# A change to a kernel

A Trainium2 kernel in Tile for eight cores. Each change is traced through the code before it is run; then its result is given, and at the end why.

## The inputs

From the reference program:

~~~python
D_MODEL = 2048
BATCH = 1
SEQ = 256
DEPTH = 2
N_MIXERS = 2
N_CONF = (DEPTH + 1) // 2
N_MAMBA = DEPTH // 2
CONF_KERNEL = 31
D_FF = 4 * D_MODEL
MB_EXPAND = 2
D_INNER = MB_EXPAND * D_MODEL
MB_HEADDIM = 64
MB_HEADS = D_INNER // MB_HEADDIM
MB_GROUPS = 8
MB_HPG = MB_HEADS // MB_GROUPS
MB_STATE = 128
MB_CONV = 4
MB_CHUNK = 128
MB_CONV_CH = D_INNER + 2 * MB_GROUPS * MB_STATE
MB_IN_COLS = 2 * D_INNER + 2 * MB_GROUPS * MB_STATE + MB_HEADS
EPS = 1e-6
kernel_name = "hybrid_conformer_conv_mamba2_ssd_adaln"
_drawn_inputs = setup_float32
def setup_float32(seed: int = 0) -> dict:
    key = jax.random.key(0)
    ks = jax.random.split(key, 32)
    f32 = jnp.float32
    def nrm(k, shape, scale):
        return jax.random.normal(k, shape, f32) * scale
    dt0 = jnp.exp(jax.random.uniform(ks[20], (N_MAMBA, MB_HEADS), f32, np.log(1e-3), np.log(1e-1)))
    dt_bias = dt0 + jnp.log(-jnp.expm1(-dt0))
    a_log = jnp.log(jax.random.uniform(ks[21], (N_MAMBA, MB_HEADS), f32, 1.0, 16.0))
    return {
        "x": nrm(ks[0], (BATCH, SEQ, D_MODEL), 1.0),
        "c": nrm(ks[1], (BATCH, D_MODEL), 1.0),
        "w_mod": nrm(ks[2], (DEPTH, D_MODEL, 6 * D_MODEL), 0.5 * D_MODEL ** -0.5),
        "b_mod": nrm(ks[3], (DEPTH, 6 * D_MODEL), 0.02),
        "norm_mix_g": 1.0 + nrm(ks[4], (DEPTH, D_MODEL), 0.02),
        "norm_mlp_g": 1.0 + nrm(ks[5], (DEPTH, D_MODEL), 0.02),
        "final_norm_g": 1.0 + nrm(ks[6], (D_MODEL,), 0.02),
        "cf_w_pw1": nrm(ks[7], (N_CONF, D_MODEL, 2 * D_MODEL), D_MODEL ** -0.5),
        "cf_b_pw1": nrm(ks[8], (N_CONF, 2 * D_MODEL), 0.02),
        "cf_w_dw": nrm(ks[9], (N_CONF, CONF_KERNEL, D_MODEL), CONF_KERNEL ** -0.5),
        "cf_b_dw": nrm(ks[10], (N_CONF, D_MODEL), 0.02),
        "cf_ln_g": 1.0 + nrm(ks[11], (N_CONF, D_MODEL), 0.02),
        "cf_ln_b": nrm(ks[12], (N_CONF, D_MODEL), 0.02),
        "cf_w_pw2": nrm(ks[13], (N_CONF, D_MODEL, D_MODEL), D_MODEL ** -0.5),
        "cf_b_pw2": nrm(ks[14], (N_CONF, D_MODEL), 0.02),
        "mb_w_in": nrm(ks[15], (N_MAMBA, D_MODEL, MB_IN_COLS), D_MODEL ** -0.5),
        "mb_conv_w": nrm(ks[16], (N_MAMBA, MB_CONV, MB_CONV_CH), MB_CONV ** -0.5),
        "mb_conv_b": nrm(ks[17], (N_MAMBA, MB_CONV_CH), 0.02),
        "mb_dt_bias": dt_bias,
        "mb_a_log": a_log,
        "mb_d": 1.0 + nrm(ks[18], (N_MAMBA, MB_HEADS), 0.02),
        "mb_norm_g": 1.0 + nrm(ks[19], (N_MAMBA, D_INNER), 0.02),
        "mb_w_out": nrm(ks[22], (N_MAMBA, D_INNER, D_MODEL), D_INNER ** -0.5),
        "mlp_w1": nrm(ks[23], (DEPTH, D_MODEL, D_FF), D_MODEL ** -0.5),
        "mlp_w2": nrm(ks[24], (DEPTH, D_FF, D_MODEL), D_FF ** -0.5),
    }
def setup_float32(seed=0):
    import zlib
    import numpy as np
    out = dict(_drawn_inputs(seed))
    spreads = {}
    factors = {'norm_mix_g': 6.126,
     'norm_mlp_g': 4.384,
     'final_norm_g': 7.93,
     'cf_b_pw1': 8.0,
     'cf_b_dw': 6.936,
     'cf_ln_g': 8.0,
     'cf_ln_b': 8.0,
     'cf_b_pw2': 8.0,
     'mb_conv_b': 54.687,
     'mb_d': 64.0,
     'mb_norm_g': 64.0}
    for name, (base, spread) in spreads.items():
        noise = np.random.default_rng([zlib.crc32(name.encode()), seed]).standard_normal(out[name].shape)
        drawn = base * np.exp(spread * noise) if base else spread * noise
        out[name] = __import__('jax').numpy.asarray(drawn.astype(out[name].dtype))
    for name, factor in factors.items():
        out[name] = (out[name] * factor).astype(out[name].dtype)
    return out
def setup_inputs():
    return {k: jnp.asarray(v).astype(jnp.bfloat16) for k, v in setup_float32(0).items()}
~~~

## The kernel

This version passes the check below. Parts that the changes do not touch are left out, as marked.

~~~python
from concourse import mybir
import concourse.bass as bass
G8 = [list(range(8))]
AX = ("core_a", "core_b", "hbm")
BF = mybir.dt.bfloat16
F32 = mybir.dt.float32
I32 = mybir.dt.int32
ET = mybir.EngineType
ACT = mybir.ActivationFunctionType
ALU = mybir.AluOpType
EPS = 1e-6
KS = list(range(0, 16, 2)) + list(range(1, 16, 2))
NRING = 12
WINDOW = 7
def input_shard_spec():
    return {
        "norm_mix_g": (None, AX),
        "norm_mlp_g": (None, AX),
        "final_norm_g": (AX,),
        "cf_w_dw": (None, None, AX),
        "cf_b_dw": (None, AX),
        "cf_ln_g": (None, AX),
# ... lines 23 to 33 left out
def kernel(tc, ins, outs):
# ... lines 35 to 46 left out
    ):
        nc.allow_non_contiguous_dma(reason="small vectors").__enter__()
        def mmps(shape, dt=F32):
            return psA.tile(shape, dt, name="mm", tag="mm")
        def smps(shape, dt=F32):
            return psB.tile(shape, dt, name="sm", tag="sm")
        def spin(n):
            ps = smps([128, 128])
            for _ in range(n):
                nc.tensor.matmul(ps[:], lhsT=identb[:], rhs=identb[:], start=True, stop=True)
        wq = []
        def wdma(dst, src):
            ins_ = nc.sync.dma_start(out=dst, in_=src)
            if len(wq) >= WINDOW:
                tc.add_manual_dep(
                    ins_.ins, wq[-WINDOW].ins.name,
                    mybir.DependencyInfo(mybir.DependencyClass.Sync, mybir.DependencyReason.DATA),
                    reason="bounded weight queue",
                )
            wq.append(ins_)
        def col_chunk(src, c0, nm):
            w = ring.tile([128, 16, 256], BF, name="w", tag="w")
            v = src.rearrange("(k p) c -> p k c", p=128)
            for q in range(8):
                wdma(w[:, 2 * q:2 * q + 2, :], v[:, 2 * q:2 * q + 2, c0])
            return w
        def row_chunk(src, kt, c0, n, nm):
            w = ring.tile([128, kt, n], BF, name="w", tag="w")
            v = src.rearrange("(k p) c -> p k c", p=128)
            n_ = min(kt, 8)
            step = kt // n_
            for q in range(n_):
                wdma(w[:, q * step:(q + 1) * step, :], v[:, q * step:(q + 1) * step, c0:c0 + n])
            return w
        identb = cp.tile([128, 128], BF, name="identb")
        identf = cp.tile([128, 128], F32, name="identf")
        triu = cp.tile([128, 128], F32, name="triu")
        trilb = cp.tile([128, 128], BF, name="trilb")
        triub = cp.tile([128, 128], BF, name="triub")
        onesf = cp.tile([128, 128], F32, name="onesf")
        onesb = cp.tile([128, 1], BF, name="onesb")
        mhalf = cp.tile([128, 1], F32, name="mhalf")
        magic = cp.tile([128, 1], I32, name="magic")
        crow = cp.tile([16, 128], BF, name="crow")
        VA = cp.tile([16, 256], BF, name="VA")
        VT = cp.tile([31, 256], BF, name="VT")
        VB = cp.tile([6, 256], BF, name="VB")
        VC = cp.tile([6, 768], BF, name="VC")
        xt = wp.tile([128, 2, 2048], BF, name="xt", tag="xt")
# ... lines 96 to 107 left out
        vb = [wp.tile([128, 286], BF, name=f"vb{a}") for a in range(2)]
        for a in range(2):
            nc.vector.memset(vb[a][:, 0:30], 0.0)
        pays = [wp.tile([128, 2, 132], BF, name=f"pay{t}") for t in range(2)]
# ... lines 112 to 122 left out
        trilf = t1p.tile([128, 128], F32, name="trilf")
        nc.gpsimd.affine_select(out=trilf[:], in_=onesf[:], compare_op=ALU.is_gt, fill=0.0, base=0,
                                pattern=[[-1, 128]], channel_multiplier=1)
        def rsqrt(y, x, hook=None):
            yi = y.bitcast(I32)
            nc.vector.tensor_scalar(yi, x.bitcast(I32), 1, None, ALU.logical_shift_right)
            nc.vector.tensor_tensor(yi, magic[:], yi, ALU.subtract)
            tq = tp.tile([128, 1], F32, name="tq")
            for c3 in (3.0, 12.0):
                nc.vector.tensor_scalar(tq[:], y, y, x, ALU.mult, ALU.mult)
                nc.vector.scalar_tensor_tensor(out=y, in0=tq[:], scalar=c3, in1=y, op0=ALU.subtract, op1=ALU.mult)
                if hook and c3 == 3.0:
                    hook()
        wm = [ins["w_mod"][i] for i in range(2)]
        def mod_chunk(i, s):
            return col_chunk(wm[i], bass.ds(pid * 256 + s * 2048, 256), f"m{i}{s}")
        w_sc = mod_chunk(0, 1)
# ... lines 140 to 145 left out
        xl = wp.tile([128, 2, 256], BF, name="xl")
# ... lines 147 to 151 left out
        csg = cp.tile([16, 128], F32, name="csg")
        chl = cp.tile([16, 2, 128], BF, name="chl")
        scT = cp.tile([128, 16, 2], BF, name="scT")
# ... lines 155 to 162 left out
        def columns(V, rows, n, name):
            pt_ = smps([128, n, rows + rows % 2], BF)
            for j in range(n):
                nc.tensor.transpose(pt_[:, j, 0:rows], V[:, 128 * j:128 * j + 128], identb[0:rows, 0:rows])
            cl = cp.tile([128, n, rows], F32, name=name)
            nc.vector.tensor_copy(cl[:], pt_[:, :, 0:rows])
            return cl
        dwc = columns(VT, 31, 2, "dwc")
        diag = wp.tile([128, 62, 128], BF, name="diag", tag="diag")
# ... lines 172 to 175 left out
        def diags(n, eng):
            for _ in range(min(n, len(dq[eng]))):
                j = dq[eng].pop(0)
                sc_ = dwc[:, j % 2, j // 2:j // 2 + 1]
                if eng:
                    nc.scalar.activation(diag[:, j, :], identb[:], ACT.Copy, scale=sc_)
                else:
                    nc.vector.tensor_scalar(diag[:, j, :], identb[:], sc_, None, ALU.mult)
        mod = [cp.tile([128, 6, 2], F32, name=f"mod{i}") for i in range(2)]
        Gs = cp.tile([128, 4, 2], F32, name="Gs")
# ... lines 186 to 205 left out
        def tick():
            if side:
                side.pop(0)()
        def drain():
            while side:
                tick()
        def mod_side(i, s, w, ev=True):
            box = []
            def one(a, k):
                if not box:
                    box.append(smps([128, 2, 2]))
                    mods[i, s] = [box[0][:, b, :] for b in range(2)]
                nc.tensor.matmul(box[0][:, a, :], lhsT=w[:, k, a * 128:a * 128 + 128], rhs=scT[:, k, :],
                                 start=(k == 0), stop=(k == 15))
                if a == 1 and k == 15 and ev:
                    mod_ev(i, s)
# ... lines 222 to 224 left out
        def mod_ev(i, s):
            pss = mods[i, s]
            for a in range(2):
                nc.vector.tensor_scalar(mod[i][:, s, a:a + 1], pss[a][:, 0:1], colsA[:, a, 6 * i + s:6 * i + s + 1], pss[a][:, 1:2],
                                        ALU.add, ALU.add)
            if s in (1, 4):
                g = colsA[:, :, 12 + i] if s == 1 else colsB[:, :, i]
                nc.vector.scalar_tensor_tensor(out=Gs[:, 2 * i + (s == 4), :], in0=mod[i][:, s, :], scalar=1.0, in1=g,
                                               op0=ALU.add, op1=ALU.mult)
        mpays = [wp.tile([128, 2], F32, name=f"mpay{j}") for j in range(2)]
        malls = [wp.tile([128, 8, 2], F32, name=f"mall{j}") for j in range(2)]
        def mod_send(j, src):
            nc.vector.tensor_copy(mpays[j][:], src)
            inc = c_.remote_dma_broadcast_einops(malls[j][:], mpays[j][:], remote_sem=c_.sems[j], repeat="R p f -> S p R f")
            c_.wait_inc(c_.sems[j], inc, acquire=[malls[j][:]])
        sall = [wp.tile([128, 8, 2], F32, name=f"sall{t}") for t in range(2)]
        def opn(stream, bufs, n=1):
            with tc.collective(replica_groups=G8, shared_outs=bufs, sems=n, stream=stream) as c__:
                c__.wait_entry_barrier(synchronizes=bufs)
            return c__
        sq_junk = wp.tile([128, 2048], BF, name="sqj", tag="la0")
        u0 = wp.tile([128, 2, 16, 130], BF, name="u0", tag="u0")
        gmix = wp.tile([128, 16], F32, name="gmix")
        def x_sq(t):
            ss = tp.tile([128, 2], F32, name="ss")
            for q in range(2):
                nc.scalar.activation(sq_junk[:, 0:1024], xt[:, t, 1024 * q:1024 * q + 1024], ACT.Square, accum_out=ss[:, q:q + 1])
            return ss
        def x_rs(ss):
            rs = tp.tile([128, 1], F32, name="rs")
            nc.vector.tensor_add(rs[:], ss[:, 0:1], ss[:, 1:2])
            nc.vector.tensor_scalar(rs[:], rs[:], 1.0 / 2048, EPS, ALU.mult, ALU.add)
            nc.gpsimd.tensor_tensor(rs[:], rs[:], mhalf[:], ALU.pow)
            return rs
        def x_xn(t, rs):
            xn = wp.tile([128, 2048], BF, name=f"xn{t}", tag=f"xn{t}")
            nc.vector.tensor_scalar(xn[:], xt[:, t, :], rs[:], None, ALU.mult)
            return xn
        def x_tr(xn):
            pxs = []
            for q in range(2):
                px = mmps([128, 8, 128], BF)
                for j in range(8):
                    nc.tensor.transpose(px[:, j, :], xn[:, (8 * q + j) * 128:(8 * q + j + 1) * 128], identb[:])
                pxs.append(px)
            return pxs
        def u0_mod():
            nc.vector.tensor_copy(gmix[:].rearrange("p (r a) -> p r a", a=2), malls[0][:])
        def u0_shift():
            sh = malls[1][:]
            hi, lo = (u0[:, 0, :, j].rearrange("p (r a) -> p r a", a=2) for j in (128, 129))
            nc.vector.tensor_copy(hi, sh)
            nc.vector.tensor_sub(lo, sh, hi)
        def u0_apply(t, q, pxs):
            nc.vector.tensor_mul(u0[:, t, 8 * q:8 * q + 8, 0:128], pxs[q][:], gmix[:, 8 * q:8 * q + 8].unsqueeze(2).broadcast_to([128, 8, 128]))
# ... lines 280 to 301 left out
        la = [wp.tile([128, 8, 2, 128], BF, name=f"la{t}", tag=f"la{t}") for t in range(2)]
        c_la = [opn(f"l{t}", [la[t][:]]) for t in range(2)]
        def shift_send():
            mod_mm(0, 0, w_sh, True)
            mod_send(1, mod[0][:, 0, :])
        pvs = [[None, None], [None, None]]
        bcol = cp.tile([128, 2, 2], F32, name="bcol")
        def pw1(t, half, hook=None):
            w = wg if half else wa
            n = 130 if t == 0 and half == 1 else 128
            pvs[t][half] = mmps([128, 2, n])
            for m in range(2):
                for k in range(16):
                    nc.tensor.matmul(pvs[t][half][:, m, :], lhsT=w[:, k, m * 128:m * 128 + 128], rhs=u0[:, t, k, 0:n],
                                     start=(k == 0), stop=(k == 15))
                if hook and m == 0:
                    hook()
        pw1(0, 0, shift_send)
        gt_ = wp.tile([128, 2, 8, 2, 132], BF, name="gath", tag="xt")
        gath = [gt_[:, t] for t in range(2)]
        c_g = [opn(f"g{t}", [gath[t]]) for t in range(2)]
        recvs = []
        for t in range(2):
            rt_ = wp.tile([128, 2, 8, 128], BF, name=f"recv{t}", tag=f"xn{t}")
            recvs.append([rt_[:, a] for a in range(2)])
        c_x = [opn("x0", recvs[0], 2), None]
        dtb = cp.tile([128, 8], BF, name="dtb")
        alog = cp.tile([128, 8], BF, name="alog")
        dsk = cp.tile([128, 4], BF, name="dsk")
        fg = cp.tile([128, 256], BF, name="fg")
# ... lines 332 to 347 left out
        maskneg = cp.tile([128, 128], BF, name="maskneg")
        nc.gpsimd.tensor_scalar(maskneg[:], trilf[:], -1e30, None, ALU.mult)
        hT = [[wp.tile([128, 2, 128], F32, name=f"hT{t}_{v}", tag=f"hT{t}_{v % 2}") for v in range(4)] for t in range(2)]
        def bias_cols():
            psh = smps([128, 2, 2])
            for m in range(2):
                for k in range(16):
                    nc.tensor.matmul(psh[:, m, :], lhsT=wa[:, k, m * 128:m * 128 + 128], rhs=u0[:, 0, k, 128:130],
                                     start=(k == 0), stop=(k == 15))
            for half in (1, 0):
                for m in range(2):
                    hi, lo = ((pvs[0][1][:, m, 128:129], pvs[0][1][:, m, 129:130]) if half else (psh[:, m, 0:1], psh[:, m, 1:2]))
                    nc.vector.tensor_scalar(bcol[:, m, half:half + 1], hi, colsA[:, m, 14 + half:15 + half], lo, ALU.add, ALU.add)
        def glu(t):
            for m in range(2):
                sg = tp.tile([128, 128], F32, name="sg")
                nc.scalar.activation(sg[:], pvs[t][1][:, m, 0:128], ACT.Sigmoid, bias=bcol[:, m, 1:2])
                nc.vector.scalar_tensor_tensor(out=vb[m][:, 30 + 128 * t:158 + 128 * t], in0=pvs[t][0][:, m, 0:128],
                                               scalar=bcol[:, m, 0:1], in1=sg[:], op0=ALU.add, op1=ALU.mult)
        def x_res(t):
            ph = smps([128, 2, 128], BF)
            for a in range(2):
                nc.tensor.transpose(ph[:, a, :], xl[:, t, a * 128:(a + 1) * 128], identb[:])
            nc.scalar.copy(hT[t][0][:], ph[:])
        def rowdiag(cols_, n, scale):
            dg = tp.tile([128, n, 128], F32, name=f"dg{n}")
            for j in range(n):
                nc.vector.tensor_scalar(dg[:, j, :], identf[:], cols_[:, j:j + 1], scale, ALU.mult, ALU.mult)
            return dg
        def rowmm(dg, n):
            pb = smps([128, n, 128])
            nc.tensor.matmul(pb[:], lhsT=onesf[:], rhs=dg[:], start=True, stop=True)
            return pb
        def rowbc(cols_, n, tag, scale=1.0, pool=None):
            pb = rowmm(rowdiag(cols_, n, scale), n)
            rb = (pool or tp).tile([128, n, 128], F32, name=f"rb{n}{tag}")
            nc.vector.tensor_copy(rb[:], pb[:])
            return rb
        spay = [wp.tile([128, 2], F32, name=f"spay{t}") for t in range(2)]
        lpay = [wp.tile([128, 2, 128], BF, name=f"lpay{t}") for t in range(2)]
        ys, ybs = [], []
        for t in range(2):
            ys.append(wp.tile([128, 2, 128], F32, name=f"y{t}", tag=f"y{t}"))
            ybs.append(wp.tile([128, 2, 2, 128], BF, name=f"yb{t}", tag=f"yb{t}"))
        def dwconv_mm(t, a, hook=None):
            pc = mmps([128, 128])
            for j in range(31):
                if hook and j == 14:
                    hook()
                nc.tensor.matmul(pc[:], lhsT=diag[:, 2 * j + a, :], rhs=vb[a][:, 128 * t + j:128 * t + j + 128],
                                 start=(j == 0), stop=(j == 30))
            return pc
        def dwconv_post(t, a, pc):
            nc.vector.tensor_scalar(ys[t][:, a, :], pc[:], colsB[:, a, 2:3], None, ALU.add)
            nc.scalar.activation(ybs[t][:, 1, a], pc[:], ACT.Square, bias=colsB[:, a, 2:3])
            nc.vector.tensor_copy(ybs[t][:, 0, a], ys[t][:, a, :])
        def dwconv(t, a):
            dwconv_post(t, a, dwconv_mm(t, a))
        def ln_stats(t):
            pst = smps([128, 2])
            for q in range(2):
                for a in range(2):
                    nc.tensor.matmul(pst[:, q:q + 1], lhsT=ybs[t][:, q, a, :], rhs=onesb[:], start=(a == 0), stop=(a == 1))
            nc.vector.tensor_scalar(spay[t][:], pst[:], 1.0 / 2048, None, ALU.mult)
            inc = c_st[t].remote_dma_broadcast_einops(sall[t][:], spay[t][:], remote_sem=c_st[t].sems[0], repeat="R p f -> S p R f")
            c_st[t].wait_inc(c_st[t].sems[0], inc, acquire=[sall[t][:]])
        def ln_p1(t, hook=None):
            st = tp.tile([128, 2], F32, name="st")
            nc.vector.tensor_reduce(st[:], sall[t][:].rearrange("p r f -> p f r"), mybir.AxisListType.X, ALU.add)
            va = tp.tile([128, 1], F32, name="va")
            nc.vector.tensor_scalar(va[:], st[:, 0:1], st[:, 0:1], st[:, 1:2], ALU.mult, ALU.subtract)
            nc.vector.tensor_scalar(va[:], va[:], -1.0, EPS, ALU.mult, ALU.add)
            rr = tp.tile([128, 2], F32, name="rr")
            if hook:
                hook()
            rsqrt(rr[:, 0:1], va[:])
            nc.vector.tensor_mul(rr[:, 1:2], st[:, 0:1], rr[:, 0:1])
            return rowdiag(rr, 2, 1.0 / 16)
        def ln_p2(t, c, dg=None, rb=None):
            rb = rb or rowmm(dg, 2)
            yn = t1p.tile([128, 2, 128], F32, name="yn")
            for a in range(2):
                nc.vector.tensor_mul(yn[:, a, :], ys[t][:, a, :], rb[:, 0, :])
                nc.vector.tensor_sub(yn[:, a, :], yn[:, a, :], rb[:, 1, :])
                nc.scalar.activation(lpay[t][:, a, :], yn[:, a, :], ACT.Silu, scale=colsB[:, a, 3:4], bias=colsB[:, a, 4:5])
                inc = c.remote_dma_broadcast_einops(la[t][:, :, a, :], lpay[t][:, a, :], remote_sem=c.sems[0], repeat="R p f -> S p R f")
            c.wait_inc(c.sems[0], 2 * inc, acquire=[la[t][:]])
        def g_bc(t, a):
            c = c_g[t]
            inc = c.remote_dma_broadcast_einops(gath[t][:, :, a, :], pays[t][:, a, :], remote_sem=c.sems[0], repeat="R p f -> S p R f")
            if a:
                c.wait_inc(c.sems[0], 2 * inc, acquire=[gath[t]])
        def send_a(t, h, i, which, a):
            if a == 0:
                nc.vector.tensor_copy(pays[t][:, :, 128:129], mod[i][:, 0 if which == 0 else 3, :].unsqueeze(2))
            nc.vector.tensor_scalar(pays[t][:, a, 0:128], h[:, a, :], Gs[:, 2 * i + which, a:a + 1], None, ALU.mult)
            nc.scalar.activation(hs[t][:, a, :], h[:, a, :], ACT.Square)
            if a == 0:
                g_bc(t, 0)
        def send_b(t, c):
            pay = pays[t]
            pst = smps([128, 1])
            for a in range(2):
                nc.tensor.matmul(pst[:], lhsT=hs[t][:, a, :], rhs=onesb[:], start=(a == 0), stop=(a == 1))
            nc.vector.tensor_copy(pay[:, 1, 130:131], pst[:])
            nc.vector.tensor_sub(pay[:, 1, 131:132], pst[:], pay[:, 1, 130:131])
            g_bc(t, 1)
        hs = [wp.tile([128, 2, 128], BF, name=f"hs{t}") for t in range(2)]
        def send_h(t, h, i, which, c):
            for a in range(2):
                send_a(t, h, i, which, a)
            send_b(t, c)
        def norm_r1(t, nm):
            st = tp.tile([128, 1], F32, name="st1")
            nc.vector.tensor_reduce(st[:], gath[t][:, :, 1, 130:132], mybir.AxisListType.XY, ALU.add)
            ms = tp.tile([128, 1], F32, name="ms")
            nc.vector.tensor_scalar(ms[:], st[:], 1.0 / 2048, EPS, ALU.mult, ALU.add)
            rc = wp.tile([128, 1], F32, name=f"rc{t}_{nm}")
            rsqrt(rc[:], ms[:])
            return rc, rowdiag(rc, 1, 1.0 / 16)
        def norm_r2(t, dg):
            pb = rowmm(dg, 1)
            rb = wp.tile([128, 1, 128], F32, name=f"rb1h{t}")
            nc.vector.tensor_copy(rb[:], pb[:])
            return rb
        pb2 = cp.tile([128, 2], F32, name="pb2")
        hb = [wp.tile([128, 2, 128], F32, name=f"hb{t}") for t in range(2)]
        def pw2(t, hook=None):
            pm = [mmps([128, 128]) for m in range(2)]
            for m in range(2):
                for k in KS:
                    nc.tensor.matmul(pm[m][:], lhsT=w_pw2[:, k, m * 128:m * 128 + 128], rhs=la[t][:, k // 2, k % 2, :],
                                     start=(k == 0), stop=(k == 15))
                nc.vector.scalar_tensor_tensor(out=hT[t][1][:, m, :], in0=pm[m][:], scalar=mod[0][:, 2, m:m + 1], in1=hb[t][:, m, :],
                                               op0=ALU.mult, op1=ALU.add)
                send_a(t, hT[t][1], 0, 1, m)
            if hook:
                hook()
# ... lines 486 to 501 left out
        warm = cp.tile([1, 8], F32, name="warm")
# ... lines 503 to 510 left out
        def mk_hb(t):
            for a in range(2):
                nc.vector.tensor_scalar(hb[t][:, a, :], hT[t][0][:, a, :], pb2[:, a:a + 1], None, ALU.add)
        mk_hb(0)
        mod_ev(0, 4)
# ... lines 516 to 526 left out
        def mk_parts(t):
            pt_ = wp.tile([128, 2, 8, 128], BF, name=f"part{t}", tag=f"la{t}")
            parts[t] = [pt_[:, a] for a in range(2)]
        def evac_norm(t, ps, n, rb):
            tm = tp.tile([128, 2, 128], F32, name="tm")
            sc = tp.tile([128, 2], F32, name="shc")
            nc.vector.tensor_copy(sc[:, 0:n], ps[:, 0:n, 128])
            nc.vector.tensor_mul(tm[:, 0:n, :], ps[:, 0:n, 0:128], rb[:].broadcast_to([128, n, 128]))
            return tm, sc
        def mm_k16(ps_ap, w, m, g):
            for k in range(16):
                nc.tensor.matmul(ps_ap, lhsT=w[:, k, m * 128:m * 128 + 128], rhs=g[:, k // 2, k % 2, 0:129],
                                 start=(k == 0), stop=(k == 15))
                tick()
        hid = [wp.tile([128, 8, 128], BF, name=f"hid{t}") for t in range(2)]
        def mlp1(t, w1, nm, ev=None):
            def evac(q):
                tm, sc = evac_norm(t, pss[q], 2, rb)
                r_ = tp.tile([128, 2, 128], F32, name="rl")
                for j in range(2):
                    nc.scalar.activation(r_[:, j, :], tm[:, j, :], ACT.Relu, bias=sc[:, j:j + 1])
                nc.scalar.activation(hid[t][:, 2 * q:2 * q + 2, :], r_[:], ACT.Square)
            pss = []
            for q in range(4):
                ps = mmps([128, 2, 129])
                for j in range(2):
                    mm_k16(ps[:, j, :], w1[q], j, gath[t])
                pss.append(ps)
                if q == 0:
                    _, dg = norm_r1(t, nm)
                if q == 1:
                    rb = norm_r2(t, dg)
                    evac(0)
                if q:
                    evac(q)
                for f in (ev or {}).get(q, ()):
                    f()
        def a2a(t, a, c):
            inc = c.remote_dma_broadcast_einops(recvs[t][a], parts[t][a], remote_sem=c.sems[a], rearrange="R p S f -> S p R f")
            c.wait_inc(c.sems[a], inc, acquire=[recvs[t][a]])
        def evac_part(t, a, q, ps):
            if q == 0:
                nc.vector.tensor_copy(parts[t][a][:, 4 * q:4 * q + 4, :], ps[:])
            else:
                nc.scalar.copy(parts[t][a][:, 4 * q:4 * q + 4, :], ps[:])
        def mlp2(t, w2, c, mid=None, hook=None):
            pss = [[None, None], [None, None]]
            def mm(a, q, j, lo, hi):
                S = 4 * q + j
                if lo == 0 and j == 0:
                    pss[a][q] = mmps([128, 4, 128])
                for k in range(lo, hi):
                    c0 = (S % 2) * 256 + a * 128
                    nc.tensor.matmul(pss[a][q][:, j, :], lhsT=w2[S // 2][:, k, c0:c0 + 128], rhs=hid[t][:, k, :],
                                     start=(k == 0), stop=(k == 7))
# ... lines 582 to 596 left out
        def reduce_(t, a):
            rd = tp.tile([128, 128], F32, name=f"rd{a}")
            nc.vector.tensor_reduce(rd[:], recvs[t][a].rearrange("p r f -> p f r"), mybir.AxisListType.X, ALU.add)
            return rd
        red = {}
        def reduce_early(t, a):
            red[t, a] = reduce_(t, a)
        def residual(t, a, hin, hout, g):
            rd = red.pop((t, a), None) or reduce_(t, a)
            nc.vector.scalar_tensor_tensor(out=hout[:, a, :], in0=rd[:], scalar=g[:, a:a + 1], in1=hin[:, a, :],
                                           op0=ALU.mult, op1=ALU.add)
# ... lines 608 to 610 left out
        def send_1():
            send_b(1, c_g[1])
            c_x[1] = opn("x1", recvs[1], 2)
# ... lines 614 to 616 left out
        mk_parts(1)
        c_g[0] = opn("g0", [gath[0]])
        colsC = columns(VC, 6, 6, "colsC")
        diagm = wp.tile([128, 24, 128], BF, name="diagm", tag="u0")
        dmq = list(range(24))
        def mk_diagm():
            for j in range(6):
                k = dmq.pop(0)
                if j % 2:
                    nc.scalar.activation(diagm[:, k, :], identb[:], ACT.Copy, scale=colsC[:, k // 4, k % 4:k % 4 + 1])
                else:
                    nc.vector.tensor_scalar(diagm[:, k, :], identb[:], colsC[:, k // 4, k % 4:k % 4 + 1], None, ALU.mult)
        mlp2(0, w2, c_x[0], hook=mk_diagm)
        g20, g11 = mod[0][:, 5, :], mod[1][:, 2, :]
        def resid(t, a, v, g, i, which):
            def f():
                residual(t, a, hT[t][v], hT[t][v + 1], g)
                send_a(t, hT[t][v + 1], i, which, a)
            return f
        def send(t, x=True):
            def f():
                send_b(t, c_g[t])
                c_x[t] = opn(f"x{t}", recvs[t], 2)
            return f
        def mods_b():
            mod_side(1, 1, w_11)
            mod_side(1, 0, w_10)
            mod_side(0, 5, w_05)
        mlp1(1, w1, "0", {1: [mods_b], 3: [drain, resid(0, 0, 1, g20, 1, 0)]})
        wi = ins["mb_w_in"][0]
        wdt = cp.tile([128, 16, 8], BF, name="wdt")
        wdma(wdt[:], wi.rearrange("(k p) c -> p k c", p=128)[:, :, bass.ds(pid * 8 + 10240, 8)])
        wBC = ring.tile([128, 16, 256], BF, name="w", tag="w")
# ... lines 650 to 654 left out
        wZ = [col_chunk(wi, bass.ds(pid * 512 + 256 * q, 256), "wz") for q in range(2)]
        w_12 = mod_chunk(1, 2)
        MB = wp.tile([128, 62, 128], BF, name="MB", tag="diag")
        mbf = MB[:].rearrange("p a b -> p (a b)")
        mo = 0
        def carve(*shape):
            nonlocal mo
            n = 1
            for d in shape:
                n *= d
            v = mbf[:, mo:mo + n]
            mo += n
            if len(shape) == 2:
                return v.rearrange("p (a b) -> p a b", a=shape[0])
            return v
# ... lines 670 to 672 left out
        Abc = cp.tile([128, 8], F32, name="Abc")
        nc.scalar.activation(Abc[:], alog[:], ACT.Exp)
        dskf = cp.tile([128, 4], F32, name="dskf")
# ... lines 676 to 680 left out
        xde = wp.tile([128, 8, 64], BF, name="xde")
        dts = [wp.tile([128, 8], F32, name=f"dt{t}") for t in range(2)]
        dA = [wp.tile([128, 2, 8], BF, name=f"dA{t}") for t in range(2)]
        def w_dt(t):
            g = gath[t]
            pd = smps([128, 2, 8])
            for k in range(16):
                nc.tensor.matmul(pd[:, 0, :], lhsT=g[:, k // 2, k % 2, 0:128], rhs=wdt[:, k, :], start=(k == 0), stop=(k == 15))
            for k in range(16):
                nc.tensor.matmul(pd[:, 1, :], lhsT=g[:, k // 2, k % 2, 128:129].broadcast_to([128, 128]), rhs=wdt[:, k, :],
                                 start=(k == 0), stop=(k == 15))
            return pd
        rbs = [None, None]
        def dt_post(t, pd, rc):
            db = tp.tile([128, 8], F32, name="db")
            nc.vector.tensor_add(db[:], pd[:, 1, :], dtb[:])
            dr = tp.tile([128, 8], F32, name="dr")
            nc.vector.tensor_scalar(dr[:], pd[:, 0, :], rc[:], 1.0 / 16, ALU.mult, ALU.mult)
            nc.vector.tensor_add(dr[:], dr[:], db[:])
            na = tp.tile([128, 8], F32, name="na")
            nc.vector.tensor_scalar(na[:], dr[:], -1.0, None, ALU.mult)
            nc.vector.tensor_tensor(na[:], na[:], dr[:], ALU.min)
            nc.scalar.activation(na[:], na[:], ACT.Exp)
            nc.scalar.activation(na[:], na[:], ACT.Ln, bias=1.0)
            return dr, na
        def dt_post_b(t, dr, na):
            nc.vector.scalar_tensor_tensor(out=dts[t][:], in0=dr[:], scalar=0.0, in1=na[:], op0=ALU.max, op1=ALU.add)
            da = tp.tile([128, 8], F32, name="da")
            nc.vector.tensor_mul(da[:], dts[t][:], Abc[:])
            nc.vector.tensor_copy(dA[t][:, 0, :], da[:])
            nc.vector.tensor_sub(dA[t][:, 1, :], da[:], dA[t][:, 0, :])
            nc.vector.tensor_scalar(ndA[t][:], dA[t][:], -1.0, None, ALU.mult)
        def w_main(t, w):
            ps = mmps([128, 2, 129])
            for j in range(2):
                mm_k16(ps[:, j, :], w, j, gath[t])
            return ps
        def xbc_post(t, m0, ps):
            tm, sc = evac_norm(t, ps, 2, rbs[t])
            for j in range(2):
                nc.scalar.activation(xbc[:, m0 + j, 3 + 128 * t:131 + 128 * t], tm[:, j, :], ACT.Identity, bias=sc[:, j:j + 1])
        def w_conv(t, m0):
            pc = mmps([128, 2, 128])
            for j in range(2):
                for tap in range(4):
                    nc.tensor.matmul(pc[:, j, :], lhsT=diagm[:, 4 * (m0 + j) + tap, :],
                                     rhs=xbc[:, m0 + j, 128 * t + tap:128 * t + tap + 128], start=(tap == 0), stop=(tap == 3))
            for j in range(2):
                nc.scalar.activation(xc[t][:, m0 + j, :], pc[:, j, :], ACT.Silu, bias=colsC[:, m0 + j, 4:5])
        def z_post(t, q, ps):
            tm, sc = evac_norm(t, ps, 2, rbs[t])
            for j in range(2):
                nc.scalar.activation(zs[t][:, 2 * q + j, :], tm[:, j, :], ACT.Silu, bias=sc[:, j:j + 1])
        ndA = [wp.tile([128, 2, 8], BF, name=f"ndA{t}") for t in range(2)]
        est = wp.tile([128, 8], F32, name="est")
        diagD = wp.tile([128, 4, 128], BF, name="diagD")
        for a in range(4):
            nc.gpsimd.tensor_scalar(diagD[:, a, :], identb[:], dskf[:, a:a + 1], None, ALU.mult)
        def ssd_x(t):
            px = smps([128, 4, 128], BF)
            for a in range(4):
                nc.tensor.transpose(px[:, a, :], xc[t][:, a, :], identb[:])
            nc.vector.tensor_mul(xdt[t], px[:].rearrange("p a (s f) -> p (a s) f", s=2),
                                 dts[t][:].unsqueeze(2).broadcast_to([128, 8, 64]))
        def ssd_end():
            pa = smps([128, 8])
            for j in range(2):
                nc.tensor.matmul(pa[:], lhsT=trilb[:], rhs=dA[0][:, j, :], start=(j == 0), stop=(j == 1))
            return pa
        def ssd_mm(t):
            pcb = smps([128, 128])
            nc.tensor.matmul(pcb[:], lhsT=xc[t][:, 4, :], rhs=xc[t][:, 5, :], start=True, stop=True)
            pbs = []
# ... lines 754 to 766 left out
        def ssd_exp(t, pp):
            pcb, pbs = pp
            cm = tp.tile([128, 128], BF, name="cb")
            nc.vector.tensor_copy(cm[:], pcb[:])
            for hh in range(2):
                ex = tp.tile([128, 4, 128], BF, name="ex")
                nc.scalar.activation(ex[:], pbs[hh][:], ACT.Exp)
                nc.vector.tensor_mul(scr[t][:, 4 * hh:4 * hh + 4, :], ex[:], cm[:].unsqueeze(1).broadcast_to([128, 4, 128]))
        yoff = wp.tile([128, 4, 128], BF, name="yoff")
        def ssd_off_mm():
            pcb = smps([128, 128])
            nc.tensor.matmul(pcb[:], lhsT=xc[0][:, 4, :], rhs=xc[1][:, 5, :], start=True, stop=True)
            cb = tp.tile([128, 128], BF, name="cb01")
# ... lines 780 to 785 left out
            er = t1p.tile([128, 4, 128], F32, name="er")
            nc.scalar.activation(er[:], prow[:], ACT.Exp)
            return cb, er
        def ssd_off(cb, er):
            po = mmps([128, 4, 128])
            for a in range(4):
                nc.tensor.matmul(po[:, a, :], lhsT=xde[:].rearrange("p h f -> p (h f)")[:, 128 * a:128 * a + 128], rhs=cb[:], start=True, stop=True)
            nc.vector.tensor_mul(yoff[:], po[:], er[:])
        yns = [wp.tile([128, 4, 128], BF, name=f"ynm{t}") for t in range(2)]
        ysqs = [t1p.tile([128, 4, 128], BF, name="ysq") for t in range(2)]
        def ssd_y(t):
            py = mmps([128, 4, 128])
            if t:
                nc.tensor.matmul(py[:], lhsT=identb[:], rhs=yoff[:], start=True, stop=False)
            for a in range(4):
                nc.tensor.matmul(py[:, a, :], lhsT=diagD[:, a, :], rhs=xc[t][:, a, :], start=(t == 0), stop=False)
                for h in (2 * a, 2 * a + 1):
                    nc.tensor.matmul(py[64 * (h % 2):64 * (h % 2) + 64, a, :], lhsT=xdt[t][:, h, :], rhs=scr[t][:, h, :],
                                     start=False, stop=(t == 0 or a == 3))
            return py
        def ssd_gate(t, py):
            yg = t1p.tile([128, 4, 128], F32, name="t1")
            nc.vector.tensor_mul(yg[:], py[:], zs[t])
            nc.scalar.activation(ysqs[t][:], yg[:], ACT.Square)
            for a in range(4):
                if a < 2:
                    nc.vector.tensor_scalar(yns[t][:, a, :], yg[:, a, :], colsC[:, a, 5:6], None, ALU.mult)
                else:
                    nc.scalar.activation(yns[t][:, a, :], yg[:, a, :], ACT.Copy, scale=colsC[:, a, 5:6])
        def ssd_norm(t):
            pst = smps([128, 1])
            for a in range(4):
                nc.tensor.matmul(pst[:], lhsT=ysqs[t][:, a, :], rhs=onesb[:], start=(a == 0), stop=(a == 3))
            ms = tp.tile([128, 1], F32, name="msm")
            nc.vector.tensor_scalar(ms[:], pst[:], 1.0 / 512, EPS, ALU.mult, ALU.add)
            rc = tp.tile([128, 1], F32, name="rcm")
            rsqrt(rc[:], ms[:])
            return rowdiag(rc, 1, 1.0 / 16)
        def ssd_rb(dg):
            pb = rowmm(dg, 1)
            rb = tp.tile([128, 1, 128], F32, name="rb1m")
            nc.vector.tensor_copy(rb[:], pb[:])
            return rb
        def w_out_mm(t, a):
            pss = []
            for q in range(2):
                ps = mmps([128, 4, 128])
                for j in range(4):
                    S = 4 * q + j
# ... lines 835 to 841 left out
        def w_out_ev(t, a, pss, rb):
            for q in range(2):
                nc.vector.tensor_mul(parts[t][a][:, 4 * q:4 * q + 4, :], pss[q][:], rb[:].broadcast_to([128, 4, 128]))
            a2a(t, a, c_x[t])
        def warmup(f):
            nc.scalar.activation(warm[:], onesf[0:1, 0:8], f)
        g2b = wp.tile([128, 2, 128], F32, name="g2b")
        g2d = wp.tile([128, 2, 128], F32, name="g2d")
        def g2b_a():
            mod_ev(1, 5)
            for a in range(2):
                nc.vector.tensor_scalar(g2d[:, a, :], identf[:], mod[1][:, 5, a:a + 1], None, ALU.mult)
        def g2b_b():
            pg2 = smps([128, 2, 128])
            nc.tensor.matmul(pg2[:], lhsT=onesf[:], rhs=g2d[:], start=True, stop=True)
            nc.scalar.copy(g2b[:], pg2[:])
        def mid():
            send(0)()
            c_g[1] = opn("g1", [gath[1]])
        resid(0, 1, 1, g20, 1, 0)()
        mlp2(1, w2, c_x[1], mid)
        pd = w_dt(0)
        nc.vector.tensor_scalar(Abc[:], Abc[:], -1.0, None, ALU.mult)
        rc, dg = norm_r1(0, "m")
        wout = [row_chunk(ins["mb_w_out"][0], 4, 1024 * q, 1024, "wo") for q in range(2)]
        w_14 = mod_chunk(1, 4)
        w_13 = mod_chunk(1, 3)
        w1b = [col_chunk(ins["mlp_w1"][1], slice(256 * q, 256 * q + 256), "w1") for q in range(4)]
        w_15 = mod_chunk(1, 5)
        pBC = w_main(0, wBC)
        rbs[0] = norm_r2(0, dg)
        xbc_post(0, 4, pBC)
        dn = dt_post(0, pd, rc)
        reduce_early(1, 0)
        pX0 = w_main(0, wX[0])
# ... lines 877 to 891 left out
        z_post(0, 1, pZ1)
        rc, dg = norm_r1(1, "m")
        pp = ssd_mm(0)
        pa = ssd_end()
        ssd_exp(0, pp)
        nc.scalar.activation(est[:], pa[:], ACT.Exp)
        nc.vector.tensor_mul(xde[:], xdt[0], est[:].unsqueeze(2).broadcast_to([128, 8, 64]))
        c_g[0] = opn("g0", [gath[0]])
        pd = w_dt(1)
        pBC = w_main(1, wBC)
        rbs[1] = norm_r2(1, dg)
        xbc_post(1, 4, pBC)
        dn = dt_post(1, pd, rc)
        py = ssd_y(0)
        ssd_gate(0, py)
# ... lines 907 to 938 left out
        py = ssd_y(1)
        z_post(1, 1, pZ1)
        ssd_gate(1, py)
        mod_mm(1, 5, w_15, defer=True)
        send(0)()
        dgm = ssd_norm(1)
        g2b_a()
        c_g[1] = opn("g1", [gath[1]])
        po0 = w_out_mm(1, 0)
        rbm = ssd_rb(dgm)
# ... lines 949 to 953 left out
        htok = [wp.tile([128, 2, 128], F32, name=f"htok{t}", tag=f"yb{t}") for t in range(2)]
        def mk_htok(t):
            ph = smps([128, 2, 128])
            for a in range(2):
                nc.tensor.transpose(ph[:, a, :], hT[t][3][:, a, :], identf[:])
            nc.scalar.copy(htok[t][:], ph[:])
        ov = out[0].rearrange("(t p) d -> t p d", p=128)
        fpay = [[wp.tile([128, 132 if a else 128], BF, name=f"fpay{t}_{a}") for a in range(2)] for t in range(2)]
        fa_ = wp.tile([128, 2, 2080], BF, name="fall", tag="u0")
        fall = [[fa_[:, t, 1024 * a:1024 + 1056 * a].rearrange("p (r f) -> p r f", r=8) for a in range(2)] for t in range(2)]
        for t in range(2):
            nc.vector.memset(fpay[t][1][:, 128:132], 0.0)
        def mlp2f(t, a, c, pre=None):
            pss = [mmps([128, 2, 128]) for q in range(4)]
            def mm(q, lo, hi):
                for k in range(lo, hi):
                    nc.tensor.matmul(pss[q][:], lhsT=hid[t][:, k, :],
                                     rhs=w2b[q][:, k, :].rearrange("p (s f) -> p s f", s=2)[:, :, a * 128:a * 128 + 128],
                                     start=(k == 0), stop=(k == 7))
# ... lines 973 to 977 left out
            for q in range(4):
                mm(q, 6 if a == 0 else 0, 8)
                dst = parts[t][a][:, 2 * q:2 * q + 2, :]
                if q % 2 == 0:
                    nc.vector.tensor_copy(dst, pss[q][:])
                else:
                    nc.scalar.copy(dst, pss[q][:])
            a2a(t, a, c)
        hfs = [wp.tile([128, 2, 128], F32, name=f"hf{t}", tag=f"y{t}") for t in range(2)]
        sqs = [wp.tile([128, 2], F32, name=f"sqf{t}") for t in range(2)]
        def fin_bc(t, a):
            c = c_f[t]
            inc = c.remote_dma_broadcast_einops(fall[t][a], fpay[t][a][:], remote_sem=c.sems[a], repeat="R p f -> S p R f")
            c.wait_inc(c.sems[a], inc, acquire=[fall[t][a]])
        def fin_a(t, a):
            if t:
                rd = smps([128, 128])
                for r in range(8):
                    nc.tensor.matmul(rd[:], lhsT=identb[:], rhs=recvs[t][a][:, r, :], start=(r == 0), stop=(r == 7))
            else:
                rd = reduce_(t, a)
            hf = hfs[t]
            nc.vector.tensor_mul(hf[:, a, :], rd[:], g2b[:, a, :])
            nc.vector.tensor_add(hf[:, a, :], hf[:, a, :], htok[t][:, a, :])
            jk = tp.tile([128, 128], BF, name="jk")
            nc.scalar.activation(jk[:], hf[:, a, :], ACT.Square, accum_out=sqs[t][:, a:a + 1])
            nc.vector.tensor_mul(fpay[t][a][:, 0:128], hf[:, a, :], fg[:, a * 128:a * 128 + 128])
            if a == 0:
                fin_bc(t, 0)
        def fin_send(t):
            sq1 = tp.tile([128, 1], F32, name="sqs")
            nc.vector.tensor_add(sq1[:], sqs[t][:, 0:1], sqs[t][:, 1:2])
            nc.vector.tensor_copy(fpay[t][1][:, 128:129], sq1[:])
            nc.vector.tensor_sub(fpay[t][1][:, 129:130], sq1[:], fpay[t][1][:, 128:129])
            fin_bc(t, 1)
        def fin_out(t):
            st = tp.tile([128, 1], F32, name="stf")
            nc.vector.tensor_reduce(st[:], fall[t][1][:, :, 128:130], mybir.AxisListType.XY, ALU.add)
            rc = tp.tile([128, 1], F32, name="rcf")
            nc.vector.tensor_scalar(rc[:], st[:], 1.0 / 2048, EPS, ALU.mult, ALU.add)
            if t:
                nc.gpsimd.tensor_tensor(rc[:], rc[:], mhalf[:], ALU.pow)
            else:
                rs_ = tp.tile([128, 1], F32, name="rsf")
                rsqrt(rs_[:], rc[:])
                nc.vector.tensor_scalar(rc[:], rs_[:], 1.0 / 16, None, ALU.mult)
            n0 = 6
            ots = [ring.tile([128, (n0, 8 - n0)[h], 256], BF, name=f"ot{t}_{h}", tag="w") for h in range(2)]
            for h in range(2):
                r0, r1 = ((0, n0), (n0, 8))[h]
                for a in range(2):
                    src = fall[t][a][:, r0:r1, 0:128]
                    dst = ots[h][:, :, 128 * a:128 * a + 128]
                    if h == 0:
                        nc.vector.tensor_scalar(dst, src, rc[:], None, ALU.mult)
                    else:
                        nc.scalar.activation(dst, src, ACT.Copy, scale=rc[:])
                (nc.sync, nc.scalar)[h].dma_start(out=ov[t][:, 256 * r0:256 * r1], in_=ots[h][:].rearrange("p r f -> p (r f)"))
        c_f = [None, None]
        mlp1(0, w1b, "1", {1: [resid(1, 0, 2, g11, 1, 1)], 2: [resid(1, 1, 2, g11, 1, 1)]})
        def pre1():
            send(1)()
            c_f[0] = opn("g0", fall[0], 2)
        mlp2f(0, 0, c_x[0], pre1)
        mk_htok(0)
        mlp2f(0, 1, c_x[0])
        mk_htok(1)
        mlp1(1, w1b, "1", {1: [lambda: fin_a(0, 0)], 3: [lambda: fin_a(0, 1), lambda: fin_send(0)]})
        c_f[1] = opn("g1", fall[1], 2)
        mlp2f(1, 0, c_x[1])
        fin_out(0)
# ... lines 1049 to 1054 left out
~~~

## The check

Each version is built for the chip and then run in the instruction-level simulator with its race detector on. The run must end, and the outputs must be finite and agree with the reference within bounds. A version can fail by a data race, a semaphore race, a deadlock, NaN or inf, wrong values, a read of memory that it has not written, or a refusal by the build. The simulator fills memory that was never written with NaN and refuses most reads of bytes that still belong to an earlier tile. Tile gives a tile its slot at its first write; tiles of one tag take their slots in the order in which the code first writes them, while other ready work may be reordered; a deadlock over slots is found when the kernel is built.

## Change 1, to the kernel above

~~~diff
--- before.py
+++ after.py
@@ -449,8 +449,7 @@
             pst = smps([128, 1])
             for a in range(2):
                 nc.tensor.matmul(pst[:], lhsT=hs[t][:, a, :], rhs=onesb[:], start=(a == 0), stop=(a == 1))
-            nc.vector.tensor_copy(pay[:, 1, 130:131], pst[:])
-            nc.vector.tensor_sub(pay[:, 1, 131:132], pst[:], pay[:, 1, 130:131])
+            nc.vector.tensor_copy(pay[:, 1, 130:132].bitcast(F32), pst[:])
             g_bc(t, 1)
         hs = [wp.tile([128, 2, 128], BF, name=f"hs{t}") for t in range(2)]
         def send_h(t, h, i, which, c):
@@ -459,7 +458,7 @@
             send_b(t, c)
         def norm_r1(t, nm):
             st = tp.tile([128, 1], F32, name="st1")
-            nc.vector.tensor_reduce(st[:], gath[t][:, :, 1, 130:132], mybir.AxisListType.XY, ALU.add)
+            nc.vector.tensor_reduce(st[:], gath[t][:, :, 1, 130:132].bitcast(F32), mybir.AxisListType.XY, ALU.add)
             ms = tp.tile([128, 1], F32, name="ms")
             nc.vector.tensor_scalar(ms[:], st[:], 1.0 / 2048, EPS, ALU.mult, ALU.add)
             rc = wp.tile([128, 1], F32, name=f"rc{t}_{nm}")
@@ -683,17 +682,19 @@
         dA = [wp.tile([128, 2, 8], BF, name=f"dA{t}") for t in range(2)]
         def w_dt(t):
             g = gath[t]
-            pd = smps([128, 2, 8])
+            n = 1 if t else 2
+            pd = smps([128, n, 8])
             for k in range(16):
                 nc.tensor.matmul(pd[:, 0, :], lhsT=g[:, k // 2, k % 2, 0:128], rhs=wdt[:, k, :], start=(k == 0), stop=(k == 15))
-            for k in range(16):
+            for k in range(16 if n == 2 else 0):
                 nc.tensor.matmul(pd[:, 1, :], lhsT=g[:, k // 2, k % 2, 128:129].broadcast_to([128, 128]), rhs=wdt[:, k, :],
                                  start=(k == 0), stop=(k == 15))
             return pd
         rbs = [None, None]
+        db = wp.tile([128, 8], F32, name="db")
         def dt_post(t, pd, rc):
-            db = tp.tile([128, 8], F32, name="db")
-            nc.vector.tensor_add(db[:], pd[:, 1, :], dtb[:])
+            if t == 0:
+                nc.vector.tensor_add(db[:], pd[:, 1, :], dtb[:])
             dr = tp.tile([128, 8], F32, name="dr")
             nc.vector.tensor_scalar(dr[:], pd[:, 0, :], rc[:], 1.0 / 16, ALU.mult, ALU.mult)
             nc.vector.tensor_add(dr[:], dr[:], db[:])
@@ -866,8 +867,8 @@
         wout = [row_chunk(ins["mb_w_out"][0], 4, 1024 * q, 1024, "wo") for q in range(2)]
         w_14 = mod_chunk(1, 4)
         w_13 = mod_chunk(1, 3)
+        w_15 = mod_chunk(1, 5)
         w1b = [col_chunk(ins["mlp_w1"][1], slice(256 * q, 256 * q + 256), "w1") for q in range(4)]
-        w_15 = mod_chunk(1, 5)
         pBC = w_main(0, wBC)
         rbs[0] = norm_r2(0, dg)
         xbc_post(0, 4, pBC)
@@ -984,7 +985,6 @@
                     nc.scalar.copy(dst, pss[q][:])
             a2a(t, a, c)
         hfs = [wp.tile([128, 2, 128], F32, name=f"hf{t}", tag=f"y{t}") for t in range(2)]
-        sqs = [wp.tile([128, 2], F32, name=f"sqf{t}") for t in range(2)]
         def fin_bc(t, a):
             c = c_f[t]
             inc = c.remote_dma_broadcast_einops(fall[t][a], fpay[t][a][:], remote_sem=c.sems[a], repeat="R p f -> S p R f")
@@ -1000,19 +1000,15 @@
             nc.vector.tensor_mul(hf[:, a, :], rd[:], g2b[:, a, :])
             nc.vector.tensor_add(hf[:, a, :], hf[:, a, :], htok[t][:, a, :])
             jk = tp.tile([128, 128], BF, name="jk")
-            nc.scalar.activation(jk[:], hf[:, a, :], ACT.Square, accum_out=sqs[t][:, a:a + 1])
+            nc.scalar.activation(jk[:], hf[:, a, :], ACT.Square, accum_out=fpay[t][1][:, 128 + 2 * a:130 + 2 * a].bitcast(F32))
             nc.vector.tensor_mul(fpay[t][a][:, 0:128], hf[:, a, :], fg[:, a * 128:a * 128 + 128])
             if a == 0:
                 fin_bc(t, 0)
         def fin_send(t):
-            sq1 = tp.tile([128, 1], F32, name="sqs")
-            nc.vector.tensor_add(sq1[:], sqs[t][:, 0:1], sqs[t][:, 1:2])
-            nc.vector.tensor_copy(fpay[t][1][:, 128:129], sq1[:])
-            nc.vector.tensor_sub(fpay[t][1][:, 129:130], sq1[:], fpay[t][1][:, 128:129])
             fin_bc(t, 1)
         def fin_out(t):
             st = tp.tile([128, 1], F32, name="stf")
-            nc.vector.tensor_reduce(st[:], fall[t][1][:, :, 128:130], mybir.AxisListType.XY, ALU.add)
+            nc.vector.tensor_reduce(st[:], fall[t][1][:, :, 128:132].bitcast(F32), mybir.AxisListType.XY, ALU.add)
             rc = tp.tile([128, 1], F32, name="rcf")
             nc.vector.tensor_scalar(rc[:], st[:], 1.0 / 2048, EPS, ALU.mult, ALU.add)
             if t:
@@ -1021,18 +1017,16 @@
                 rs_ = tp.tile([128, 1], F32, name="rsf")
                 rsqrt(rs_[:], rc[:])
                 nc.vector.tensor_scalar(rc[:], rs_[:], 1.0 / 16, None, ALU.mult)
-            n0 = 6
-            ots = [ring.tile([128, (n0, 8 - n0)[h], 256], BF, name=f"ot{t}_{h}", tag="w") for h in range(2)]
-            for h in range(2):
-                r0, r1 = ((0, n0), (n0, 8))[h]
+            for h, (r0, r1) in enumerate(((0, 3), (6, 8), (3, 6))):
+                ot = ring.tile([128, r1 - r0, 256], BF, name=f"ot{t}_{h}", tag="w")
                 for a in range(2):
                     src = fall[t][a][:, r0:r1, 0:128]
-                    dst = ots[h][:, :, 128 * a:128 * a + 128]
-                    if h == 0:
+                    dst = ot[:, :, 128 * a:128 * a + 128]
+                    if h == 1:
+                        nc.scalar.activation(dst, src, ACT.Copy, scale=rc[:])
+                    else:
                         nc.vector.tensor_scalar(dst, src, rc[:], None, ALU.mult)
-                    else:
-                        nc.scalar.activation(dst, src, ACT.Copy, scale=rc[:])
-                (nc.sync, nc.scalar)[h].dma_start(out=ov[t][:, 256 * r0:256 * r1], in_=ots[h][:].rearrange("p r f -> p (r f)"))
+                (nc.sync, nc.scalar)[h == 1].dma_start(out=ov[t][:, 256 * r0:256 * r1], in_=ot[:].rearrange("p r f -> p (r f)"))
         c_f = [None, None]
         mlp1(0, w1b, "1", {1: [resid(1, 0, 2, g11, 1, 1)], 2: [resid(1, 1, 2, g11, 1, 1)]})
         def pre1():
~~~

### Trace

1. The hunks, in order.
 a. `send_b`: the two bf16 writes (hi and lo) become one fp32 copy from `pst` (PSUM, tag "sm") into `pay[:, 1, 130:132].bitcast(F32)`.
 b. `norm_r1`: the reduce reads `gath[t][:, :, 1, 130:132].bitcast(F32)`.
 c. `w_dt`: `n = 1 if t else 2`; `pd` has shape [128, n, 8]; the second matmul group runs for t=0 only.
 d. `dt_post`: `db` becomes a single tile of `wp`, written for t=0 only.
 e. `w_15` is loaded before `w1b` in ring tag "w".
 f. `sqs` is removed; `fin_a` sends `accum_out` into `fpay[t][1]`, columns 128:130 or 130:132, as fp32.
 g. `fin_send` loses its three vector instructions.
 h. `fin_out` reduces `fall[t][1][:, :, 128:132].bitcast(F32)`.
 i. The output is cut into three ring tiles instead of two.

2. Hunk a, alignment. `pays` is [128, 2, 132] bf16. Element [1, 130] is at 132 + 130 = 262 elements, byte 524, which is 4 × 131. A row of a partition is 264 elements, an even number, so the fp32 view has a whole step. The Trainium skill's SBUF page requires an operand to start at a multiple of its element size; 524 meets that if the tile base does, and SBUF tiles are padded far beyond 4 bytes. The source is one fp32 PSUM column read by VectorE, which is legal. The view is [128, 1] against `pst[:]` at [128, 1].

3. Hunk b. `gath` is a slice of `gt_` [128, 2, 8, 2, 132]. For rank r the element is t·2112 + r·264 + 262: r=0 gives 262, r=3 gives 1054, r=7 gives 2110; all are even, and t=1 adds 2112, also even. The view is [128, 8, 1] fp32. Reducing over XY sums eight values. Before, it summed sixteen bf16 halves, eight hi and eight lo; the new total is the same sum with less rounding. Does any other printed reader still take columns 130 and 131 as bf16 numbers? `mm_k16` stops at 0:129, and `w_dt` takes 0:128 and 128:129. None does. The broadcast carries the bits as bf16, and the low half of an fp32 may form a bf16 NaN pattern. The copy is bf16 to bf16 with no arithmetic, and the only printed reader restores the fp32, so no NaN enters a computation.

4. Order for hunks a and b. `g_bc(t, 1)` follows the copy and sends `pays[t][:, 1, :]`, a range that covers 130:132, so Tile orders the send after the copy. The receive is covered by `c.wait_inc(c.sems[0], 2 * inc, acquire=[gath[t]])`, whose count still matches two broadcasts, a=0 and a=1. No wait or increment has changed.

5. Hunks c and d. Is `db` of token block 0 valid for block 1? `db` is column 128 of `gath` times `wdt`, plus `dtb`. `send_a` fills column 128 with `mod[i][:, 0 if which == 0 else 3, :]`; for i=1, which=0, both t carry `mod[1][:, 0]`. The lhsT is that column broadcast to 128, so every token row of `pd[:, 1, :]` is equal. Neither the values nor the row depend on t. `wdt` is the same. The value is therefore right.

6. Is it written before it is read, and does it last? `dt_post(0, pd, rc)` is printed before `pX0`, and `dt_post(1, pd, rc)` comes after `w_dt(1)`. For t=0, n=2 and `pd[:, 1, :]` is written by 16 matmuls, start at k=0 and stop at k=15. For t=1, `pd` is [128, 1, 8], only `[:, 0, :]` is touched, and `dt_post` skips the index 1 read. `db` is allocated once, so nothing printed rotates its slot away. Both writer and reader are VectorE instructions, whose dependency Tile tracks; the readers only read it. Growth of `wp` for `db` is 32 bytes.

7. The two groups in `pd` for t=0 are sequential in one bank: group 0 ends at its k=15 before group 1 starts. Clearing bits at group 1's start does not clear data, and group 0 is finished, so its sums remain.

8. Hunk e: can the new ring order block? Counting tiles from wBC = 0: wX 1–2, wZ 3–4, w_12 5, wout 6–7, w_14 8, w_13 9. Then before: w1b 10–13, w_15 14. After: w_15 10, w1b 11–14. Twelve slots mean that tile 12 needs one earlier tile free, 13 two and 14 three; the first to be used up are wBC, wX[0] and w_12. Those are used up by the `w_main(1, ...)` work, before `mlp1(0, w1b)`. `w_15` now waits for something older than before, and its reader `mod_mm(1, 5, w_15, defer=True)` precedes `mlp1(0, w1b, ...)`. The window in `wdma` only links a DMA to the seventh earlier one, which keeps pointing backwards. The position of w2b lies in lines left out. No backward edge appears.

9. Hunks f and g. `fpay[t][1]` is [128, 132] bf16. Columns 128:130 start at byte 256, 130:132 at byte 260; each view is one fp32, [128, 1], in SBUF. `fin_a(t, 0)` fills the first and `fin_a(t, 1)` the second; the earlier memset of 128:132 is ordered by overlap. Does `accum_out` add to old content? The old `sqs` had no printed memset and its two columns were used as plain sums, and the memset leaves 0.0 here, so either behaviour gives the same value. When a=0, `fin_bc(t, 0)` sends `fpay[t][0]`, a different tile. `fin_send` sends `fpay[t][1]` only after `fin_a(t, 1)`, as in `[lambda: fin_a(0, 1), lambda: fin_send(0)]`. For t=1 the calls are in lines left out, and the old `fin_send` needed both `sqs` columns at that same point.

10. Hunk h. `fall[t][1]` spans elements 1024:2080, eight rows of 132. Column 128 of rank r is at 1152 + 132r + 2080t: 1152, 1548 for r=3, 2076 for r=7; all even. The view is [128, 8, 2] fp32, sixteen partial sums: two halves from each of eight ranks. That is the whole sum of squares; `1.0 / 2048` still fits. Outputs read only 0:128, so no raw bits reach the result.

11. Hunk i. The trips give rows 0:3, 6:8 and 3:6, widths 3 + 2 + 3 = 8. DRAM columns are 0:768, 1536:2048 and 768:1536, disjoint and complete. `[h == 1]` picks scalar for the middle piece and sync for the others. Each `ot` receives both a halves before its DMA. A tile is at most 3·256·2 = 1536 bytes, below the 8192 of a ring slot. With w2b at 15–18, if it has four tiles, `fin_out(0)` takes 19–21, in the slots of wZ[1], w_15 and wout[0], and `fin_out(1)` takes 22–24, in those of wout[1], w1b[0], w1b[1]. `mlp1(1, w1b, ...)`, their last user, stands before `fin_out(0)`. Nothing is held by a later consumer.

12. Weighing: no printed line yields a failure. The riskiest new access is the fp32 total carried through bf16 payloads; the even offsets 262 + 264r and 1152 + 132r, with readers limited to 0:129 and 0:128, close it. What remains is how the builder treats a widening bitcast on a strided view. The forecast is a pass.

Verdict before the run: it passes the check (chance of passing: 85 in 100).

### Result

The version produced NaN or inf.

~~~text
concourse.bass_interp.WorkerFailure: Worker process crashed during simulation: 7 (exit code 1)
Worker 7 raised bass_rust.NonfiniteError: pay0_155 has 1 nan elements, 0.005918560606060606%
~~~

## Trying a fix

Worker 7 reports one NaN in `pay0_155`. One element is 0.0059185606...% of 16896 = 128 × 132, the size of the bf16 source `pays[0][:, a, :]` in `g_bc`. Changed `send_b` puts fp32 bits into columns 130:132 and calls `g_bc(t, 1)`. The low 16 bits are arbitrary mantissa bits; read alone as bf16, they can have an all-ones exponent. Step 3 saw this pattern but took the copy as harmless; the finiteness check reads its source in the view's type. The transfer needs a view that keeps both halves together. An fp32 view of source and destination does that and keeps the change's total; ordinary bf16 pairs stay finite, since the upper one supplies the exponent. `fin_bc` has the same slip with `fpay[t][1]`, columns 128:132.

~~~diff
--- before.py
+++ after.py
@@ -435,5 +435,5 @@
         def g_bc(t, a):
             c = c_g[t]
-            inc = c.remote_dma_broadcast_einops(gath[t][:, :, a, :], pays[t][:, a, :], remote_sem=c.sems[0], repeat="R p f -> S p R f")
+            inc = c.remote_dma_broadcast_einops(gath[t][:, :, a, :].bitcast(F32), pays[t][:, a, :].bitcast(F32), remote_sem=c.sems[0], repeat="R p f -> S p R f")
             if a:
                 c.wait_inc(c.sems[0], 2 * inc, acquire=[gath[t]])
@@ -988,5 +988,5 @@
         def fin_bc(t, a):
             c = c_f[t]
-            inc = c.remote_dma_broadcast_einops(fall[t][a], fpay[t][a][:], remote_sem=c.sems[a], repeat="R p f -> S p R f")
+            inc = c.remote_dma_broadcast_einops(fall[t][a].bitcast(F32), fpay[t][a][:].bitcast(F32), remote_sem=c.sems[a], repeat="R p f -> S p R f")
             c.wait_inc(c.sems[a], inc, acquire=[fall[t][a]])
         def fin_a(t, a):
~~~

Each 132-element row becomes 66 fp32 words, and a 128-element row 64; all starts and row steps are even, so the same bytes move. Words 65 of `pays`, and 64 and 65 of `fpay`, are the real sums. `ln_stats` already broadcasts fp32. Sends, counts and acquired buffers stay the same. The remaining risks are the strided bitcast inside the remote send and a later fault in the final output, which the first run may not have reached. Chance of passing: 86 in 100.

The patched version passed the check.

The run confirms that fp32 operands in `g_bc` and `fin_bc` let the change pass; the patched version was not run on a chip. The patch only quiets the check: the same bytes move, with the same sends and counts, and the whole change is kept. No run tested the `fin_bc` hunk alone, so the need for it is not proven. The printed code shows no third send of fp32 bits as bf16.

## Why change 1 failed

The rule: the check also judges what a `repeat=` broadcast like this one reads, at the operand's dtype. It follows from the message's element count and from the patch, which changes only that dtype. The earlier lines wrote two true bf16 numbers, each finite. Of 65536 low halves, 254 are NaN patterns as bf16: about 0.5 per send and core at 128 partitions if the bits are random.

On a chip the bf16-to-bf16 broadcast is a plain byte copy without a cast (the Trainium skill's DMA page), and `norm_r1` restores the fp32, so only the checker objects.

The trace in hindsight. Step 3 went wrong. It saw the hazard, "the low half of an fp32 may form a bf16 NaN pattern", and closed it with "so no NaN enters a computation". That assumed the check looks at arithmetic only, while the section on the check lists "NaN or inf" as a failure without that limit. Nor is "None does" true of the printed readers: the broadcast in `g_bc` has the operand `pays[t][:, a, :]`, still bf16, and reads column 130 at that dtype. Setting that operand beside the new `.bitcast(F32)` write, and counting NaN patterns over 128 partitions, eight cores and several sends, would have shown that a hit was very likely.

Step 10 is right about the output, since "no raw bits reach the result", but it does not look at the send in `fin_bc`, which reads the raw halves of `fpay` as bf16. Step 12's "no printed line yields a failure" is false: the bf16 send in `g_bc` is printed. The step named the right access as the riskiest but closed it with offsets and with which columns are read. It put the remaining doubt on a widening bitcast, which the patched version itself uses. The offsets in steps 2 and 10 hold on recount; they settle alignment, not the dtype of the sends.

To carry over. When a change packs fp32 bits into a bf16 payload, check the dtype of every operand that moves those bytes, the broadcast included: this simulator reports a NaN pattern in the source of a `repeat=` broadcast like this one even if no arithmetic reads it as bf16.
